# A change to a kernel

A Trainium2 kernel in raw Bass. Each change is traced through the code before it is run; then its result is given, and at the end why.

## The inputs

From the reference program:

~~~python
D_MODEL = 1024
BATCH = 1
SEQ = 256
DEPTH = 1
RET_HEADS = 4
RET_QK_DIM = 128
RET_V_DIM = 256
RET_CHUNK = 128
ROPE_BASE = 10000.0
MOBA_HEADS = 8
MOBA_HEAD_DIM = 128
MOBA_BLOCK = 256
MOBA_TOPK = 3
MOBA_Q_CHUNK = 16
D_FF = 2816
CONV_WIDTH = 3
NORM_EPS = 1e-6
RET_QK = RET_HEADS * RET_QK_DIM
RET_V = RET_HEADS * RET_V_DIM
MOBA_W = MOBA_HEADS * MOBA_HEAD_DIM
IN_SPLITS = (RET_QK, RET_QK, RET_V, RET_V, MOBA_W, MOBA_W, MOBA_W)
D_IN = RET_QK * 2 + RET_V * 2 + MOBA_W * 3
kernel_name = "hybrid_retention_moba_convffn"
_drawn_inputs = setup_inputs
def setup_inputs(seed: int = 0) -> dict:
    key = jax.random.key(seed)
    ks = jax.random.split(key, 18)
    f32 = jnp.float32
    def nrm(k, shape, fan_in):
        return jax.random.normal(k, shape, f32) * (fan_in ** -0.5)
    def gain(k, shape):
        return 1.0 + 0.02 * jax.random.normal(k, shape, f32)
    def small(k, shape):
        return 0.02 * jax.random.normal(k, shape, f32)
    L = DEPTH
    return {
        "x": jax.random.normal(ks[0], (BATCH, SEQ, D_MODEL), f32),
        "attn_norm": gain(ks[1], (L, D_MODEL)),
        "w_in": nrm(ks[2], (L, D_MODEL, D_IN), D_MODEL),
        "ret_norm_gain": gain(ks[3], (L, RET_V)),
        "ret_norm_bias": small(ks[4], (L, RET_V)),
        "moba_q_gain": gain(ks[5], (L, MOBA_HEAD_DIM)),
        "moba_k_gain": gain(ks[6], (L, MOBA_HEAD_DIM)),
        "w_ret_o": nrm(ks[7], (L, RET_V, D_MODEL), RET_V),
        "w_moba_o": nrm(ks[8], (L, MOBA_W, D_MODEL), MOBA_W),
        "w_gate": nrm(ks[9], (L, D_MODEL, 2 * D_MODEL), D_MODEL),
        "b_gate": small(ks[10], (L, 2 * D_MODEL)),
        "w_out": nrm(ks[11], (L, D_MODEL, D_MODEL), D_MODEL),
        "ffn_norm": gain(ks[12], (L, D_MODEL)),
        "w_up": nrm(ks[13], (L, D_MODEL, 2 * D_FF), D_MODEL),
        "conv_w": nrm(ks[14], (L, CONV_WIDTH, 2 * D_FF), CONV_WIDTH),
        "conv_b": small(ks[15], (L, 2 * D_FF)),
        "w_down": nrm(ks[16], (L, D_FF, D_MODEL), D_FF),
    }
def setup_inputs(seed=0):
    import zlib
    import numpy as np
    out = dict(_drawn_inputs(seed))
    spreads = {}
    factors = {'attn_norm': 3.532,
     'ret_norm_gain': 8.0,
     'ret_norm_bias': 8.0,
     'moba_q_gain': 8.0,
     'moba_k_gain': 8.0,
     'b_gate': 8.0,
     'ffn_norm': 12.365,
     'conv_b': 12.013}
    for name, (base, spread) in spreads.items():
        noise = np.random.default_rng([zlib.crc32(name.encode()), seed]).standard_normal(out[name].shape)
        drawn = base * np.exp(spread * noise) if base else spread * noise
        out[name] = __import__('jax').numpy.asarray(drawn.astype(out[name].dtype))
    for name, factor in factors.items():
        out[name] = (out[name] * factor).astype(out[name].dtype)
    return out
~~~

## The kernel

This version passes the check below. Parts that the changes do not touch are left out, as marked.

~~~python
import math
import numpy as np
import concourse.bass as bass
from concourse import mybir
from contextlib import ExitStack
P = 128
SEQ, D = 256, 1024
NT = SEQ // P
KT = D // P
RET_HEADS, RET_QK, RET_V = 4, 128, 256
MOBA_HEADS, HEAD = 8, 128
D_FF = 2816
EPS = 1e-6
BLOCK_COLS = 512
HALF_ELEMS = 2048
SLOTS = 4
UP_COLS = 256
UP_BLOCKS = D_FF // UP_COLS
DOWN_HALVES = D_FF // P // 2
WARM_UP = 17, 6
QK_SCALE = 1.0 / math.sqrt(HEAD)
MASKED = -3.0e38
(V_R0, V_R1, Q_R, K_R, G_R0, G_R1, Q_M0, Q_M1, K_M0, K_M1, V_M0, V_M1,
 GATE_R0, GATE_R1, RET_O0, RET_O1, GATE_M0, GATE_M1, MOBA_O0, MOBA_O1,
 OUT0, OUT1, UP0) = range(23)
DOWN_FIRST_HALF = 2 * (UP0 + UP_BLOCKS)
HALVES = DOWN_FIRST_HALF + DOWN_HALVES
UNITS = {}
for _name, _count in (("h", 4), ("ret_scores", 4), ("ret_out", 4), ("q_m0", 2), ("ret_t0", 2),
                      ("q_m1", 2), ("ret_t1", 2), ("k_m0", 2), ("k_m1", 2), ("scores0", 4), ("scores1", 4),
                      ("probs0", 4), ("moba_out0", 2), ("probs1", 4), ("moba_out1", 2), ("h2", 4)):
    UNITS[_name] = (sum(c for _, c in UNITS.values()), _count)
def unit(name, j):
    return UNITS[name][0] + j
COL_Q_GAIN, COL_K_GAIN, COL_RET_GAIN, COL_RET_BIAS, COL_GATE_BIAS, COL_CONV = 0, 1, 2, 10, 18, 34
CONV_COLS = 16 * UP_BLOCKS
COLS = COL_CONV + CONV_COLS
def hybrid_layer(nc, x, weights, gain_rows, cols, ident_in, mask_in, rotary_in, decay_in, out):
    f32 = mybir.dt.float32
    f32r = mybir.dt.float32r
    ALU = mybir.AluOpType
    ACT = mybir.ActivationFunctionType
    x_view = x.rearrange("(t p) d -> p t d", p=P)
    out_view = out.rearrange("(t p) d -> p t d", p=P)
    with ExitStack() as ctx:
        def sb(name, shape, dt=f32):
            return ctx.enter_context(nc.sbuf_tensor(name, shape, dt))
        def sem(name):
            return ctx.enter_context(nc.semaphore(name))
        raw = [sb(f"w_raw{r}", [P, HALF_ELEMS]) for r in range(SLOTS)]
        w_hi = [sb(f"w_hi{r}", [P, HALF_ELEMS], f32r) for r in range(SLOTS)]
        w_lo = [sb(f"w_lo{r}", [P, HALF_ELEMS], f32r) for r in range(SLOTS)]
        h_hi = sb("h_hi", [P, KT, SEQ], f32r)
        h_lo = sb("h_lo", [P, KT, SEQ], f32r)
        a_hi = sb("a_hi", [P, D_FF // P, SEQ], f32r)
        a_lo = sb("a_lo", [P, D_FF // P, SEQ], f32r)
        area = sb("area", [P, 8192])
        xs = sb("xs", [P, 2048])
        ys = sb("ys", [P, 2048])
        ident = sb("ident", [P, P])
        mask = sb("mask", [P, 2 * P])
        col = sb("col", [P, COLS])
        ss_x = sb("ss_x", [P, 2])
        inv_x = sb("inv_x", [P, 2])
# ... lines 65 to 84 left out
        v_r = area[:, 4096:6144].rearrange("p (t d) -> p t d", t=NT)
# ... lines 86 to 90 left out
        gain_row = area[:, 5120:6144]
        PAD = 2
        u_in = area[:, 0:2 * 4 * (PAD + SEQ)].rearrange("p (b m s) -> p b m s", b=2, m=4)
        conv = area[:, 2064:2064 + 2048].rearrange("p (b m s) -> p b m s", b=2, m=4)
        discard = a_hi[:, 2 * KT:2 * KT + 4, :].rearrange("p k (i c) -> p (k i) c", c=P)
        prod = area[:, 6144:7168].rearrange("p (b m s) -> p b m s", b=2, m=2)
        x_tok = xs[:, :].rearrange("p (t d) -> p t d", t=NT)
        y_tok = ys[:, :].rearrange("p (t d) -> p t d", t=NT)
        qn = xs[:, :].rearrange("p (b t d) -> p b t d", b=2, t=NT)
        ret_probs = xs[:, 0:1536].rearrange("p (h s) -> p h s", h=4)
        probs = [xs[:, 0:1536].rearrange("p (h s) -> p h s", h=4),
                 ys[:, 0:1536].rearrange("p (h s) -> p h s", h=4)]
        merged = ys[:, :].rearrange("p (k s) -> p k s", k=KT)
        bank = [ctx.enter_context(nc.psum_tensor(f"bank{i}", [P, 512], f32)) for i in range(8)]
        raw_loaded = [sem(f"raw_loaded{r}") for r in range(SLOTS)]
        raw_start = sem("raw_start")
        hi_ready = sem("hi_ready")
        lo_ready = sem("lo_ready")
        piece_hi = sem("piece_hi")
        piece_lo = sem("piece_lo")
        half_used = sem("half_used")
        bank_read = [sem(f"bank_read{s}") for s in range(2)]
        unit_made = sem("unit_made")
        unit_read = [sem(f"unit_read{k}") for k in range(4)]
        x_loaded = [sem(f"x_loaded{t}") for t in range(NT)]
        gain_loaded = sem("gain_loaded")
        ident_loaded = sem("ident_loaded")
        rotary_loaded = sem("rotary_loaded")
        tables_loaded = sem("tables_loaded")
        x_again = sem("x_again")
        gain2_loaded = sem("gain2_loaded")
        zeros_ready = sem("zeros_ready")
        sums_x = [sem(f"sums_x{t}") for t in range(NT)]
        inv_x_ready = sem("inv_x_ready")
        xn_ready = sem("xn_ready")
        h_hi_ready = sem("h_hi_ready")
        rot_ready = sem("rot_ready")
        gn_stats_ready = sem("gn_stats_ready")
        gn_rstd_ready = sem("gn_rstd_ready")
        sums_qk = sem("sums_qk")
# ... lines 131 to 156 left out
        pool_step = sem("pool_step")
        def ubank(u):
            return bank[4 + u % 4]
        def wait_unit_read(eng, u):
            eng.wait_ge(unit_read[u % 4], u // 4 + 1)
        def wait_bank_read(eng, b, j):
            eng.wait_ge(bank_read[b % 2], 2 * (b // 2) + j + 1)
        def block_bank(b, j):
            return bank[2 * (b % 2) + j]
        block = ctx.enter_context(nc.Block())
        @block.sync
        def _(sp):
            for t in range(NT):
                sp.dma_start(x_tok[:, t, :], x_view[:, t, :]).then_inc(x_loaded[t], 16)
            for c in range(2):
                part = slice(c * HALF_ELEMS // 2, (c + 1) * HALF_ELEMS // 2)
                sp.dma_start(raw[0][:, part], weights[0, :, part]).then_inc(raw_loaded[0] if c else raw_start, 16)
            for r in range(1, SLOTS):
                sp.dma_start(raw[r][:, :], weights[r]).then_inc(raw_loaded[r], 16)
            ROUNDS = (HALVES - SLOTS) // SLOTS
            with sp.Fori(0, ROUNDS) as i:
                for r in range(SLOTS):
                    sp.wait_ge(lo_ready, i * SLOTS + (r + 1))
                    sp.dma_start(raw[r][:, :], weights[i * SLOTS + (r + SLOTS)]).then_inc(raw_loaded[r], 16)
            for n in range(SLOTS * (ROUNDS + 1), HALVES):
                sp.wait_ge(lo_ready, n - SLOTS + 1)
                sp.dma_start(raw[n % SLOTS][:, :], weights[n]).then_inc(raw_loaded[n % SLOTS], 16)
            for t in range(NT):
                for n in range(2):
                    sp.wait_ge(out_ready, 2 * t + n + 1)
                    sp.dma_start(out_view[:, t, 512 * n:512 * n + 512],
                                 y_tok[:, t, 512 * n:512 * n + 512]).then_inc(stored, 16)
            sp.wait_ge(stored, 16 * 4)
        @block.gpsimd
        def _(pool):
            done = [0]
            def step(ins):
                done[0] += 1
                ins.then_inc(pool_step, 1)
                pool.wait_ge(pool_step, done[0])
            def inv_sqrt(dst, src, factor, width):
                step(nc.gpsimd.tensor_scalar(dst, src, factor, EPS, ALU.mult, ALU.add))
                return nc.gpsimd.tensor_tensor(dst, dst, neg_half[:, 0:width], ALU.pow)
            step(nc.gpsimd.memset(neg_half[:, :], -0.5))
            for t in range(NT):
                pool.wait_ge(sums_x[t], 1)
                inv_sqrt(inv_x[:, t:t + 1], ss_x[:, t:t + 1], 1.0 / D, 1).then_inc(inv_x_ready, 1)
            pool.wait_ge(gn_stats_ready, 1)
            inv_sqrt(gn_rstd[:, :], gn_mv[:, :, 1], 1.0, 8).then_inc(gn_rstd_ready, 1)
            for q in range(4):
                pool.wait_ge(sums_qk, 2 * (q + 1))
                inv_sqrt(inv_qk[:, q, :], ss_qk[:, q, :], 1.0 / HEAD, 8).then_inc(inv_qk_ready, 1)
            pool.wait_ge(unit_made, unit("probs0", 3) + 1)
            pool.dma_start(x_tok, x_view).then_inc(x_again, 16)
            pool.dma_start(gain_row, gain_rows[1:2, :].partition_broadcast(P)).then_inc(gain2_loaded, 16)
            pool.wait_ge(sums_x2, 2)
            step(nc.gpsimd.tensor_scalar(inv_x2[:, :], ss_x2[:, 0:NT], 1.0 / D, EPS, ALU.mult, ALU.add))
            for t in range(NT):
                pool.wait_ge(sums_x2, 3 + t)
                step(nc.gpsimd.tensor_scalar(inv_x2[:, t:t + 1], ss_x2[:, NT + t:NT + t + 1], 1.0 / D,
                                             inv_x2[:, t:t + 1], ALU.mult, ALU.add))
                nc.gpsimd.tensor_tensor(inv_x2[:, t:t + 1], inv_x2[:, t:t + 1], neg_half[:, 0:1], ALU.pow)\
                    .then_inc(inv_x2_ready, 1)
        @block.tensor
        def _(pe):
            mm = nc.tensor.matmul
            def wait_bank_free(b):
                if b >= 2:
                    wait_bank_read(pe, b - 2, 1)
            def start_unit(name, j):
                u = unit(name, j)
                if u >= 4:
                    wait_unit_read(pe, u - 4)
                return ubank(u)
            def token_half(out_banks, n, tiles, first, last, order=None, chunk0=None, before=None):
                hi = w_hi[n % SLOTS][:, :].rearrange("p (k c) -> p k c", k=4)
                lo = w_lo[n % SLOTS][:, :].rearrange("p (k c) -> p k c", k=4)
                pairs = order or [(kk, t) for kk in range(4) for t in range(NT)]
                for kk, t in pairs:
                    if before and t == 0:
                        before(kk)
                    k = tiles[kk]
                    s_hi = h_hi[:, k, P * t:P * t + P]
                    s_lo = h_lo[:, k, P * t:P * t + P]
                    o = out_banks[t][:, :]
                    mm(o, s_hi, hi[:, kk, :], start=(first and kk == 0), stop=False)
                    mm(o, s_hi, lo[:, kk, :], start=False, stop=False)
                    ins = mm(o, s_lo, hi[:, kk, :], start=False, stop=(last and kk == 3))
                    if chunk0 is not None and (kk, t) == (3, 0):
                        ins.then_inc(chunk0, 1)
                return ins
            def token_block(b):
                for h in range(2):
                    n = 2 * b + h
                    def quarter_split(kk):
                        if h == 0 and kk == 2:
                            h_transposes(1)
                        if kk < 3:
                            pe.wait_ge(piece_lo, 3 * n + kk + 1)
                        else:
                            pe.wait_ge(lo_ready, n + 1)
                    if b == 0:
                        for t in range(NT):
                            wait_unit_read(pe, unit("h", 2 * h + t))
                    else:
                        pe.wait_ge(lo_ready, n + 1)
                    if h == 0:
                        wait_bank_free(b)
                    token_half([block_bank(b, t) for t in range(NT)], n, range(4 * h, 4 * h + 4), h == 0, h == 1,
                               before=quarter_split if b == 0 else None).then_inc(half_used, 1)
            def channel_half(banks, slot, r_hi, r_lo, h):
                hi = w_hi[slot][:, :].rearrange("p (k c) -> p k c", k=4)
                lo = w_lo[slot][:, :].rearrange("p (k c) -> p k c", k=4)
                for m in range(4):
                    o = banks[m // 2][:, SEQ * (m % 2):SEQ * (m % 2) + SEQ]
                    for kk in range(4):
                        k = 4 * h + kk
                        s_hi, s_lo = hi[:, kk, P * m:P * m + P], lo[:, kk, P * m:P * m + P]
                        mm(o, s_hi, r_hi[:, k, :], start=(k == 0 and m % 2 == 0), stop=False)
                        mm(o, s_hi, r_lo[:, k, :], start=False, stop=False)
                        ins = mm(o, s_lo, r_hi[:, k, :], start=False, stop=(k == KT - 1 and m % 2 == 1))
                return ins
            def channel_block(b, r_hi, r_lo):
                for h in range(2):
                    n = 2 * b + h
                    pe.wait_ge(lo_ready, n + 1)
                    if h == 0:
                        wait_bank_free(b)
                    channel_half([block_bank(b, 0), block_bank(b, 1)], n % SLOTS, r_hi, r_lo, h)\
                        .then_inc(half_used, 1)
            def transposes(name, j, pieces):
                o = start_unit(name, j)
                for c, piece in enumerate(pieces):
                    ins = nc.tensor.transpose(o[:, P * c:P * c + P], piece, ident[:, :])
                ins.then_inc(unit_made, 1)
            def head_transposes(name, b, src):
                for t in range(NT):
                    wait_bank_read(pe, b, t)
                    transposes(name, t, [src[:, t, P * h:P * h + P] for h in range(4)])
            pe.wait_ge(zeros_ready, 1)
            def keep_warm(count):
                for _ in range(count):
                    mm(bank[7][:, :], w_lo[SLOTS - 1][:, 0:P], w_lo[SLOTS - 1][:, 0:512], start=True, stop=True)
            keep_warm(WARM_UP[0])
            pe.wait_ge(ident_loaded, 16)
            def h_transposes(kh):
                for t in range(NT):
                    pe.wait_ge(xn_ready, 2 * kh + t + 1)
                    transposes("h", 2 * kh + t, [y_tok[:, t, P * k:P * k + P] for k in range(4 * kh, 4 * kh + 4)])
            def tail_ret_scores():
                for h in range(RET_HEADS):
                    if h == 0:
                        pe.wait_ge(rot_ready, 4)
                    o = start_unit("ret_scores", h)
                    mm(o[:, 0:SEQ], kr_t[:, h, 0:P], qr_t[:, h, :], start=True, stop=False)
                    mm(o[:, SEQ:SEQ + P], kr_t[:, h, P:SEQ], qr_t[:, h, P:SEQ], start=False, stop=True)\
                        .then_inc(unit_made, 1)
            def tail_ret_out():
                wait_bank_read(pe, V_R0, 1)
                wait_bank_read(pe, V_R1, 1)
                for h in range(RET_HEADS):
                    wait_unit_read(pe, unit("ret_scores", h))
                    o = start_unit("ret_out", h)
                    v0, v1 = (v_r[:, t, RET_V * h:RET_V * h + RET_V] for t in range(NT))
# ... lines 321 to 344 left out
            def tail_moba_out(g):
# ... lines 346 to 348 left out
                for j in range(2):
                    o = start_unit(f"moba_out{g}", j)
                    for i in range(2):
                        h = 4 * g + 2 * j + i
                        wait_unit_read(pe, unit(f"probs{g}", 2 * j + i))
                        v0, v1 = (v_m[:, t, HEAD * h:HEAD * h + HEAD] for t in range(NT))
                        mm(o[:, SEQ * i:SEQ * i + SEQ], v0, probs_t[:, h, 0:SEQ], start=(i == 0), stop=False)
                        ins = mm(o[:, SEQ * i + P:SEQ * i + SEQ], v1, probs_t[:, h, SEQ:SEQ + P],
                                 start=False, stop=(i == 1))
                    ins.then_inc(unit_made, 1)
            h_transposes(0)
            keep_warm(WARM_UP[1])
            token_block(V_R0)
            token_block(V_R1)
            channel_block(Q_R, h_hi, h_lo)
            channel_block(K_R, h_hi, h_lo)
            channel_block(G_R0, h_hi, h_lo)
# ... lines 366 to 423 left out
            for j in range(DOWN_HALVES):
# ... lines 425 to 445 left out
                if not last:
                    ins.then_inc(half_used, 1)
        @block.scalar
        def _(act):
            A = nc.scalar.activation
            nc.scalar.preload_act_table(ACT.Square)
            act.dma_start(ident[:, :], ident_in).then_inc(ident_loaded, 16)
            act.dma_start(gain_row, gain_rows[0:1, :].partition_broadcast(P)).then_inc(gain_loaded, 16)
            def split(n, r=None, count=None):
                r = n % SLOTS if r is None else r
                act.wait_ge(raw_loaded[r], 16 * (n // SLOTS + 1) if count is None else count)
                if not isinstance(n, int) or n >= SLOTS:
                    act.wait_ge(half_used, n - (SLOTS - 1))
                A(w_hi[r][:, :], raw[r][:, :], ACT.Copy).then_inc(hi_ready, 1)
            def split_quarter(n, q):
                if n == 0 and q == 0:
                    act.wait_ge(raw_start, 16)
                elif q == (2 if n == 0 else 0):
                    act.wait_ge(raw_loaded[n], 16)
                c = slice(512 * q, 512 * q + 512)
                A(w_hi[n][:, c], raw[n][:, c], ACT.Copy).then_inc(piece_hi, 1)
            def h_read(j):
                kh, t = divmod(j, 2)
                act.wait_ge(unit_made, unit("h", j) + 1)
                A(h_hi[:, 4 * kh:4 * kh + 4, P * t:P * t + P],
                  ubank(unit("h", j))[:, :].rearrange("p (k s) -> p k s", k=4), ACT.Copy).then_inc(h_hi_ready, 1)
            act.wait_ge(x_loaded[0], 16)
            A(y_tok[:, 0, :], x_tok[:, 0, :], ACT.Square, accum_out=ss_x[:, 0:1]).then_inc(sums_x[0], 1)
            act.dma_start(rotary, rotary_in).then_inc(rotary_loaded, 16)
            split_quarter(0, 0)
            h_read(0)
            h_read(1)
            split_quarter(0, 1)
            split_quarter(0, 2)
            h_read(2)
            split_quarter(0, 3)
            h_read(3)
            for q in range(4):
                split_quarter(1, q)
            act.dma_start(decay, decay_in).then_inc(tables_loaded, 16)
            act.dma_start(mask[:, :], mask_in).then_inc(tables_loaded, 16)
            act.dma_start(col[:, :], cols).then_inc(tables_loaded, 16)
            for n in range(2, SLOTS):
                split(n)
            act.wait_ge(tables_loaded, 48)
            def copy_block(b, dst):
                for t in range(NT):
                    act.wait_ge(half_used, 2 * b + 2)
                    A(dst(t), block_bank(b, t)[:, :], ACT.Copy).then_inc(bank_read[b % 2], 1)
            def head_read(name, dst, gain):
                for t in range(NT):
                    u = unit(name, t)
                    act.wait_ge(unit_made, u + 1)
                    A(dst[:, :, P * t:P * t + P], ubank(u)[:, :].rearrange("p (h s) -> p h s", h=4),
                      ACT.Identity, scale=col[:, gain:gain + 1]).then_inc(unit_read[u % 4], 1)
            def silu_gates(b):
                act.wait_ge(half_used, 2 * b + 2)
                for j in range(2):
                    k = 4 * (b - G_R0) + 2 * j
                    A(g_t[:, k:k + 2, :], block_bank(b, j)[:, :].rearrange("p (m s) -> p m s", m=2), ACT.Silu)\
                        .then_inc(bank_read[b % 2], 1)
            def square_heads(b):
                act.wait_ge(half_used, 2 * b + 2)
                if b > Q_M0:
                    act.wait_ge(sums_qk, 2 * (b - Q_M0))
                for t in range(NT):
                    for h in range(4):
                        ins = A(discard[:, 4 * t + h, :], block_bank(b, t)[:, HEAD * h:HEAD * h + HEAD], ACT.Square,
                                accum_out=ss_qk[:, b - Q_M0, 4 * t + h:4 * t + h + 1])
                    ins.then_inc(sums_qk, 1)
# ... lines 516 to 526 left out
            def ret_read(g):
                for j in range(2):
                    u = unit(f"ret_t{g}", j)
                    act.wait_ge(unit_made, u + 1)
                    for i in range(2):
                        k = 4 * g + 2 * j + i
                        ins = A(ret_t[:, k, :], ubank(u)[:, SEQ * i:SEQ * i + SEQ], ACT.Identity,
                                scale=col[:, COL_RET_GAIN + k:COL_RET_GAIN + k + 1],
                                bias=col[:, COL_RET_BIAS + k:COL_RET_BIAS + k + 1])
                    ins.then_inc(unit_read[u % 4], 1)
                for j in range(2 * g, 2 * g + 2):
                    act.wait_ge(ret_gated, j + 1)
                    A(a_hi[:, 2 * j:2 * j + 2, :], ret_t[:, 2 * j:2 * j + 2, :], ACT.Copy).then_inc(ret_hi_ready, 1)
            def exps(g):
                act.wait_ge(neg_max_ready, g + 1)
                for j in range(4):
                    for c, (lo_c, hi_c) in enumerate(((0, P), (P, P + SEQ))):
                        i = 8 * g + 2 * j + c
                        ins = A(probs[g][:, j, lo_c:hi_c], probs[g][:, j, lo_c:hi_c], ACT.Exp, scale=QK_SCALE,
                                bias=neg_max[:, i:i + 1], accum_out=row_sum[:, i:i + 1])
                ins.then_inc(exp_done, 1)
# ... lines 548 to 564 left out
            def square_x2(b):
                for t in range(NT):
                    c = 512 * (b - OUT0)
                    wait_bank_read(act, b, t)
                    A(y_tok[:, t, c:c + 512], x_tok[:, t, c:c + 512], ACT.Square,
                      accum_out=ss_x2[:, 2 * (b - OUT0) + t:2 * (b - OUT0) + t + 1]).then_inc(sums_x2, 1)
            def h2_high():
                for j in (0, 2, 1, 3):
                    t, kh = divmod(j, 2)
                    u = unit("h2", j)
                    act.wait_ge(unit_made, u + 1)
                    A(h_hi[:, 4 * kh:4 * kh + 4, P * t:P * t + P],
                      ubank(u)[:, :].rearrange("p (k s) -> p k s", k=4), ACT.Copy).then_inc(h2_hi_ready[kh], 1)
            first = {
                V_R0: lambda: copy_block(V_R0, lambda t: v_r[:, t, 0:512]),
                V_R1: lambda: copy_block(V_R1, lambda t: v_r[:, t, 512:1024]),
                G_R0: lambda: silu_gates(G_R0), G_R1: lambda: silu_gates(G_R1),
                Q_M0: lambda: square_heads(Q_M0),
                Q_M1: lambda: (head_read("q_m0", qm_t[:, 0:4], COL_Q_GAIN), square_heads(Q_M1)),
# ... lines 584 to 594 left out
                OUT0: lambda: square_x2(OUT0), OUT1: lambda: (square_x2(OUT1), h2_high()),
            }
            second = {
                Q_M1: lambda: ret_read(0), K_M0: lambda: ret_read(1),
                V_M1: lambda: exps(0),
                GATE_R0: lambda: sigmoid_gates(GATE_R0, GATE_R0, 0),
                GATE_R1: lambda: probs_read(0),
# ... lines 602 to 624 left out
            def up_high(jj, k, ready):
                act.wait_ge(prod_ready, ready)
                A(a_hi[:, k, :], prod[:, jj, :, :], ACT.Copy).then_inc(a_hi_ready, 1)
# ... lines 628 to 644 left out
        def _(dve):
# ... lines 646 to 649 left out
            def step(ins):
                done[0] += 1
                ins.then_inc(dve_step, 1)
                dve.wait_ge(dve_step, done[0])
            def split(n, r=None):
                r = n % SLOTS if r is None else r
                dve.wait_ge(hi_ready, n - 1)
                tt(w_lo[r][:, :], raw[r][:, :], w_hi[r][:, :].bitcast(f32), ALU.subtract).then_inc(lo_ready, 1)
            def split_quarter(n, q):
                dve.wait_ge(piece_hi, 4 * n + q + 1)
                c = slice(512 * q, 512 * q + 512)
                tt(w_lo[n][:, c], raw[n][:, c], w_hi[n][:, c].bitcast(f32), ALU.subtract)\
                    .then_inc(piece_lo if q < 3 else lo_ready, 1)
            def normalise(c, t):
                if c == 0:
                    dve.wait_ge(inv_x_ready, t + 1)
                stt(out=y_tok[:, t, 512 * c:512 * c + 512], in0=x_tok[:, t, 512 * c:512 * c + 512],
                    scalar=inv_x[:, t:t + 1], in1=gain_row[:, 512 * c:512 * c + 512],
                    op0=ALU.mult, op1=ALU.mult).then_inc(xn_ready, 1)
            def h_rest(j):
                kh, t = divmod(j, 2)
                u = unit("h", j)
                dve.wait_ge(h_hi_ready, j + 1)
                part = (slice(None), slice(4 * kh, 4 * kh + 4), slice(P * t, P * t + P))
                tt(h_lo[part], ubank(u)[:, :].rearrange("p (k s) -> p k s", k=4), h_hi[part].bitcast(f32),
                   ALU.subtract).then_inc(unit_read[u % 4], 1)
            nc.vector.memset(w_lo[SLOTS - 1][:, 0:512].bitcast(f32), 0.0).then_inc(zeros_ready, 1)
            dve.wait_ge(x_loaded[1], 16)
            nc.vector.tensor_tensor_reduce(out=y_tok[:, 1, :], in0=x_tok[:, 1, :], in1=x_tok[:, 1, :], scale=1.0,
                                           scalar=0.0, op0=ALU.mult, op1=ALU.add,
                                           accum_out=ss_x[:, 1:2]).then_inc(sums_x[1], 1)
            dve.wait_ge(gain_loaded, 16)
            for job, *args in ((normalise, 0, 0), (normalise, 0, 1), (split_quarter, 0, 0),
                               (h_rest, 0), (h_rest, 1), (normalise, 1, 0), (split_quarter, 0, 1), (normalise, 1, 1),
                               (split_quarter, 0, 2), (h_rest, 2), (split_quarter, 0, 3), (h_rest, 3),
                               (split_quarter, 1, 0), (split_quarter, 1, 1), (split_quarter, 1, 2),
                               (split_quarter, 1, 3)):
                job(*args)
            for n in range(2, SLOTS):
                split(n)
            dve.wait_ge(rotary_loaded, 16)
            dve.wait_ge(tables_loaded, 48)
            def rotate(b):
                dve.wait_ge(half_used, 2 * b + 2)
                half = RET_QK // 2
                tmp = xs[:, 0:512].rearrange("p (h s) -> p h s", h=2)
                def spread(table, a, z):
                    return table[a:z, :].unsqueeze(1).broadcast_to([z - a, 2, SEQ])
# ... lines 698 to 732 left out
            def qk_norm(b):
                q = b - Q_M0
                dve.wait_ge(inv_qk_ready, q + 1)
                if q >= 2:
                    dve.wait_ge(unit_made, unit(f"q_m{q - 2}", 1) + 1)
                for t in range(NT):
                    tt(qn[:, q % 2, t].rearrange("p (h d) -> p h d", h=4),
                       block_bank(b, t)[:, :].rearrange("p (h d) -> p h d", h=4),
                       inv_qk[:, q, 4 * t:4 * t + 4].unsqueeze(2).broadcast_to([P, 4, HEAD]), ALU.mult)\
                        .then_inc(bank_read[b % 2], 1)
            def ret_gate(g):
                for j in range(2 * g, 2 * g + 2):
                    wait_unit_read(dve, unit(f"ret_t{g}", j % 2))
                    k = slice(2 * j, 2 * j + 2)
                    tt(ret_t[:, k, :], ret_t[:, k, :], g_t[:, k, :], ALU.mult).then_inc(ret_gated, 1)
            def ret_low(g):
                for j in range(2 * g, 2 * g + 2):
                    k = slice(2 * j, 2 * j + 2)
                    dve.wait_ge(ret_hi_ready, j + 1)
                    tt(a_lo[:, k, :], ret_t[:, k, :], a_hi[:, k, :].bitcast(f32), ALU.subtract).then_inc(ret_split, 1)
# ... lines 753 to 811 left out
            def residual(b):
                for t in range(NT):
                    if b == OUT0:
                        dve.wait_ge(half_used, 2 * OUT0 + 3)
                        dve.wait_ge(x_again, 16)
                    elif t == 0:
                        dve.wait_ge(out_chunk0, 1)
                    else:
                        dve.wait_ge(half_used, 2 * OUT0 + 4)
                    c = 512 * (b - OUT0)
                    tt(x_tok[:, t, c:c + 512], block_bank(b, t)[:, :], x_tok[:, t, c:c + 512], ALU.add)\
                        .then_inc(bank_read[b % 2], 1)
            def norm2():
# ... lines 825 to 838 left out
                for jj in range(2):
                    nc.vector.memset(u_in[:, jj, :, 0:PAD], 0.0).then_inc(prod_ready, 1)
                dve.wait_ge(prod_ready, 2)
            first = {
# ... lines 843 to 847 left out
                OUT0: lambda: residual(OUT0), OUT1: lambda: (residual(OUT1), norm2()),
            }
            second = {
                G_R1: group_norm,
                Q_M0: lambda: qk_norm(Q_M0), Q_M1: lambda: (qk_norm(Q_M1), ret_gate(0), ret_low(0)),
                K_M0: lambda: (qk_norm(K_M0), ret_gate(1), ret_low(1)),
                K_M1: lambda: qk_norm(K_M1),
# ... lines 855 to 908 left out
def _block_halves(w, columns):
    m = w[:, columns].reshape(2, 4, P, BLOCK_COLS).transpose(0, 2, 1, 3)
    return [m[0].reshape(P, HALF_ELEMS), m[1].reshape(P, HALF_ELEMS)]
def _columns(v):
    return v.reshape(-1, P).T
# ... lines 914 to 943 left out
    return rotary, decay, mask, np.eye(P, dtype=np.float32)
def kernel(x, attn_norm, w_in, ret_norm_gain, ret_norm_bias, moba_q_gain, moba_k_gain, w_ret_o, w_moba_o,
# ... lines 946 to 951 left out
    rotary, decay, mask, eye = _tables()
    arrays = {
        "x": a["x"][0],
        "weights": _pack_weights(*(a[n][0] for n in ("w_in", "w_gate", "w_ret_o", "w_moba_o", "w_out", "w_up",
                                                     "w_down"))),
        "gain_rows": np.stack([a["attn_norm"][0], a["ffn_norm"][0]]),
        "cols": np.concatenate([_columns(a["moba_q_gain"][0]), _columns(a["moba_k_gain"][0]),
                                _columns(a["ret_norm_gain"][0]), _columns(a["ret_norm_bias"][0]),
                                _columns(a["b_gate"][0]), conv_cols], 1),
# ... lines 961 to 964 left out
    args = [nc.dram_tensor(k, v.shape, mybir.dt.from_np(v.dtype), kind="ExternalInput").ap()
            for k, v in arrays.items()]
    out = nc.dram_tensor("out_dram", (SEQ, D), mybir.dt.float32, kind="ExternalOutput").ap()
# ... lines 968 to 971 left out
~~~

## The check

Each version is built for the chip and then run in the instruction-level simulator with its race detector on. The run must end, and the outputs must be finite and agree with the reference within bounds. A version can fail by a data race, a semaphore race, a deadlock, NaN or inf, wrong values, a read of memory that it has not written, or a refusal by the build. The simulator fills memory that was never written with NaN and refuses most reads of bytes that still belong to an earlier tile. The race detector takes semaphore waits and drains, with what follows from them, as order. Queue order serves between TensorE's matmuls and transposes, except in the row-tile case below; on another engine it does not order a compute instruction's write after an earlier compute instruction's read, whatever the distance. It also counts as data races, when nothing orders them, two engines on one PSUM bank and 32-partition quadrant, reads included; two matmuls from different row tiles of one tiling mode into one bank and quadrant; and two Pool instructions in which different Q7 cores both read or both write the same 16 partitions, the cores being counted from each operand's start partition. A wait on an engine's compute instruction covers its earlier compute instructions. Most reads of SBUF or PSUM bytes last written under another tensor's name are refused, padding included.

## Change 1, to the kernel above

~~~diff
--- before.py
+++ after.py
@@ -17,7 +17,7 @@
 UP_COLS = 256
 UP_BLOCKS = D_FF // UP_COLS
 DOWN_HALVES = D_FF // P // 2
-WARM_UP = 17, 6
+WARM_UP = 8
 QK_SCALE = 1.0 / math.sqrt(HEAD)
 MASKED = -3.0e38
 (V_R0, V_R1, Q_R, K_R, G_R0, G_R1, Q_M0, Q_M1, K_M0, K_M1, V_M0, V_M1,
@@ -26,7 +26,7 @@
 DOWN_FIRST_HALF = 2 * (UP0 + UP_BLOCKS)
 HALVES = DOWN_FIRST_HALF + DOWN_HALVES
 UNITS = {}
-for _name, _count in (("h", 4), ("ret_scores", 4), ("ret_out", 4), ("q_m0", 2), ("ret_t0", 2),
+for _name, _count in (("inv_row", 1), ("ret_scores", 4), ("ret_out", 4), ("q_m0", 2), ("ret_t0", 2),
                       ("q_m1", 2), ("ret_t1", 2), ("k_m0", 2), ("k_m1", 2), ("scores0", 4), ("scores1", 4),
                       ("probs0", 4), ("moba_out0", 2), ("probs1", 4), ("moba_out1", 2), ("h2", 4)):
     UNITS[_name] = (sum(c for _, c in UNITS.values()), _count)
@@ -35,7 +35,7 @@
 COL_Q_GAIN, COL_K_GAIN, COL_RET_GAIN, COL_RET_BIAS, COL_GATE_BIAS, COL_CONV = 0, 1, 2, 10, 18, 34
 CONV_COLS = 16 * UP_BLOCKS
 COLS = COL_CONV + CONV_COLS
-def hybrid_layer(nc, x, weights, gain_rows, cols, ident_in, mask_in, rotary_in, decay_in, out):
+def hybrid_layer(nc, x, x_chan, weights, gain_row_in, gain_cols, cols, ident_in, mask_in, rotary_in, decay_in, out):
     f32 = mybir.dt.float32
     f32r = mybir.dt.float32r
     ALU = mybir.AluOpType
@@ -50,6 +50,7 @@
         raw = [sb(f"w_raw{r}", [P, HALF_ELEMS]) for r in range(SLOTS)]
         w_hi = [sb(f"w_hi{r}", [P, HALF_ELEMS], f32r) for r in range(SLOTS)]
         w_lo = [sb(f"w_lo{r}", [P, HALF_ELEMS], f32r) for r in range(SLOTS)]
+        gain_col = sb("gain_col", [P, KT])
         h_hi = sb("h_hi", [P, KT, SEQ], f32r)
         h_lo = sb("h_lo", [P, KT, SEQ], f32r)
         a_hi = sb("a_hi", [P, D_FF // P, SEQ], f32r)
@@ -92,9 +93,14 @@
         PAD = 2
         u_in = area[:, 0:2 * 4 * (PAD + SEQ)].rearrange("p (b m s) -> p b m s", b=2, m=4)
         conv = area[:, 2064:2064 + 2048].rearrange("p (b m s) -> p b m s", b=2, m=4)
+        xg_hi, xg_lo = a_hi[:, 0:KT, :], a_lo[:, 0:KT, :]
+        square_out = a_hi[:, 2 * KT:2 * KT + 4, :].rearrange("p k s -> p (k s)")
+        square_out2 = a_lo[:, 2 * KT:2 * KT + 4, :].rearrange("p k s -> p (k s)")
         discard = a_hi[:, 2 * KT:2 * KT + 4, :].rearrange("p k (i c) -> p (k i) c", c=P)
         prod = area[:, 6144:7168].rearrange("p (b m s) -> p b m s", b=2, m=2)
         x_tok = xs[:, :].rearrange("p (t d) -> p t d", t=NT)
+        x_t = xs[:, :].rearrange("p (k s) -> p k s", k=KT)
+        hn_t = area[:, 2048:4096].rearrange("p (k s) -> p k s", k=KT)
         y_tok = ys[:, :].rearrange("p (t d) -> p t d", t=NT)
         qn = xs[:, :].rearrange("p (b t d) -> p b t d", b=2, t=NT)
         ret_probs = xs[:, 0:1536].rearrange("p (h s) -> p h s", h=4)
@@ -104,6 +110,11 @@
         bank = [ctx.enter_context(nc.psum_tensor(f"bank{i}", [P, 512], f32)) for i in range(8)]
         raw_loaded = [sem(f"raw_loaded{r}") for r in range(SLOTS)]
         raw_start = sem("raw_start")
+        x_chan_loaded = [sem(f"x_chan_loaded{c}") for c in range(3)]
+        gain_col_loaded = sem("gain_col_loaded")
+        xg_hi_ready = sem("xg_hi_ready")
+        xg_lo_ready = sem("xg_lo_ready")
+        hn_ready = sem("hn_ready")
         hi_ready = sem("hi_ready")
         lo_ready = sem("lo_ready")
         piece_hi = sem("piece_hi")
@@ -113,7 +124,6 @@
         unit_made = sem("unit_made")
         unit_read = [sem(f"unit_read{k}") for k in range(4)]
         x_loaded = [sem(f"x_loaded{t}") for t in range(NT)]
-        gain_loaded = sem("gain_loaded")
         ident_loaded = sem("ident_loaded")
         rotary_loaded = sem("rotary_loaded")
         tables_loaded = sem("tables_loaded")
@@ -122,8 +132,8 @@
         zeros_ready = sem("zeros_ready")
         sums_x = [sem(f"sums_x{t}") for t in range(NT)]
         inv_x_ready = sem("inv_x_ready")
-        xn_ready = sem("xn_ready")
         h_hi_ready = sem("h_hi_ready")
+        h_ready = sem("h_ready")
         rot_ready = sem("rot_ready")
         gn_stats_ready = sem("gn_stats_ready")
         gn_rstd_ready = sem("gn_rstd_ready")
@@ -166,13 +176,18 @@
         block = ctx.enter_context(nc.Block())
         @block.sync
         def _(sp):
-            for t in range(NT):
-                sp.dma_start(x_tok[:, t, :], x_view[:, t, :]).then_inc(x_loaded[t], 16)
+            def load_x_chan(c, k0, k1):
+                sp.dma_start(xs[:, SEQ * k0:SEQ * k1], x_chan[:, SEQ * k0:SEQ * k1]).then_inc(x_chan_loaded[c], 16)
             for c in range(2):
+                load_x_chan(c, 2 * c, 2 * c + 2)
                 part = slice(c * HALF_ELEMS // 2, (c + 1) * HALF_ELEMS // 2)
                 sp.dma_start(raw[0][:, part], weights[0, :, part]).then_inc(raw_loaded[0] if c else raw_start, 16)
+            load_x_chan(2, 4, KT)
             for r in range(1, SLOTS):
                 sp.dma_start(raw[r][:, :], weights[r]).then_inc(raw_loaded[r], 16)
+                if r == 2:
+                    for t in range(NT):
+                        sp.dma_start(y_tok[:, t, :], x_view[:, t, :]).then_inc(x_loaded[t], 16)
             ROUNDS = (HALVES - SLOTS) // SLOTS
             with sp.Fori(0, ROUNDS) as i:
                 for r in range(SLOTS):
@@ -208,7 +223,7 @@
                 inv_sqrt(inv_qk[:, q, :], ss_qk[:, q, :], 1.0 / HEAD, 8).then_inc(inv_qk_ready, 1)
             pool.wait_ge(unit_made, unit("probs0", 3) + 1)
             pool.dma_start(x_tok, x_view).then_inc(x_again, 16)
-            pool.dma_start(gain_row, gain_rows[1:2, :].partition_broadcast(P)).then_inc(gain2_loaded, 16)
+            pool.dma_start(gain_row, gain_row_in.partition_broadcast(P)).then_inc(gain2_loaded, 16)
             pool.wait_ge(sums_x2, 2)
             step(nc.gpsimd.tensor_scalar(inv_x2[:, :], ss_x2[:, 0:NT], 1.0 / D, EPS, ALU.mult, ALU.add))
             for t in range(NT):
@@ -228,7 +243,7 @@
                 if u >= 4:
                     wait_unit_read(pe, u - 4)
                 return ubank(u)
-            def token_half(out_banks, n, tiles, first, last, order=None, chunk0=None, before=None):
+            def token_half(out_banks, n, tiles, first, last, order=None, chunk0=None, before=None, src=(h_hi, h_lo)):
                 hi = w_hi[n % SLOTS][:, :].rearrange("p (k c) -> p k c", k=4)
                 lo = w_lo[n % SLOTS][:, :].rearrange("p (k c) -> p k c", k=4)
                 pairs = order or [(kk, t) for kk in range(4) for t in range(NT)]
@@ -236,8 +251,7 @@
                     if before and t == 0:
                         before(kk)
                     k = tiles[kk]
-                    s_hi = h_hi[:, k, P * t:P * t + P]
-                    s_lo = h_lo[:, k, P * t:P * t + P]
+                    s_hi, s_lo = (part[:, k, P * t:P * t + P] for part in src)
                     o = out_banks[t][:, :]
                     mm(o, s_hi, hi[:, kk, :], start=(first and kk == 0), stop=False)
                     mm(o, s_hi, lo[:, kk, :], start=False, stop=False)
@@ -245,25 +259,23 @@
                     if chunk0 is not None and (kk, t) == (3, 0):
                         ins.then_inc(chunk0, 1)
                 return ins
-            def token_block(b):
+            def token_block(b, src=(h_hi, h_lo)):
                 for h in range(2):
                     n = 2 * b + h
                     def quarter_split(kk):
-                        if h == 0 and kk == 2:
-                            h_transposes(1)
+                        pe.wait_ge(xg_lo_ready, 4 * h + kk + 1)
                         if kk < 3:
                             pe.wait_ge(piece_lo, 3 * n + kk + 1)
                         else:
                             pe.wait_ge(lo_ready, n + 1)
-                    if b == 0:
-                        for t in range(NT):
-                            wait_unit_read(pe, unit("h", 2 * h + t))
-                    else:
+                    if b > 0:
                         pe.wait_ge(lo_ready, n + 1)
                     if h == 0:
                         wait_bank_free(b)
                     token_half([block_bank(b, t) for t in range(NT)], n, range(4 * h, 4 * h + 4), h == 0, h == 1,
-                               before=quarter_split if b == 0 else None).then_inc(half_used, 1)
+                               before=quarter_split if b == 0 else None, src=src).then_inc(half_used, 1)
+                    if b == V_R1 and h == 0:
+                        inv_rows()
             def channel_half(banks, slot, r_hi, r_lo, h):
                 hi = w_hi[slot][:, :].rearrange("p (k c) -> p k c", k=4)
                 lo = w_lo[slot][:, :].rearrange("p (k c) -> p k c", k=4)
@@ -280,6 +292,8 @@
                 for h in range(2):
                     n = 2 * b + h
                     pe.wait_ge(lo_ready, n + 1)
+                    if b == Q_R:
+                        pe.wait_ge(h_ready, h + 1)
                     if h == 0:
                         wait_bank_free(b)
                     channel_half([block_bank(b, 0), block_bank(b, 1)], n % SLOTS, r_hi, r_lo, h)\
@@ -297,12 +311,15 @@
             def keep_warm(count):
                 for _ in range(count):
                     mm(bank[7][:, :], w_lo[SLOTS - 1][:, 0:P], w_lo[SLOTS - 1][:, 0:512], start=True, stop=True)
-            keep_warm(WARM_UP[0])
-            pe.wait_ge(ident_loaded, 16)
-            def h_transposes(kh):
+            keep_warm(WARM_UP)
+            def inv_rows():
+                pe.wait_ge(ident_loaded, 16)
+                pe.wait_ge(inv_x_ready, NT)
+                o = start_unit("inv_row", 0)
                 for t in range(NT):
-                    pe.wait_ge(xn_ready, 2 * kh + t + 1)
-                    transposes("h", 2 * kh + t, [y_tok[:, t, P * k:P * k + P] for k in range(4 * kh, 4 * kh + 4)])
+                    ins = mm(o[:, P * t:P * t + P], inv_x[:, t:t + 1].broadcast_to([P, P]), ident[:, :],
+                             start=(t == 0), stop=(t == NT - 1))
+                ins.then_inc(unit_made, 1)
             def tail_ret_scores():
                 for h in range(RET_HEADS):
                     if h == 0:
@@ -356,10 +373,8 @@
                         ins = mm(o[:, SEQ * i + P:SEQ * i + SEQ], v1, probs_t[:, h, SEQ:SEQ + P],
                                  start=False, stop=(i == 1))
                     ins.then_inc(unit_made, 1)
-            h_transposes(0)
-            keep_warm(WARM_UP[1])
-            token_block(V_R0)
-            token_block(V_R1)
+            token_block(V_R0, (xg_hi, xg_lo))
+            token_block(V_R1, (xg_hi, xg_lo))
             channel_block(Q_R, h_hi, h_lo)
             channel_block(K_R, h_hi, h_lo)
             channel_block(G_R0, h_hi, h_lo)
@@ -449,8 +464,8 @@
         def _(act):
             A = nc.scalar.activation
             nc.scalar.preload_act_table(ACT.Square)
+            act.dma_start(gain_col[:, :], gain_cols).then_inc(gain_col_loaded, 16)
             act.dma_start(ident[:, :], ident_in).then_inc(ident_loaded, 16)
-            act.dma_start(gain_row, gain_rows[0:1, :].partition_broadcast(P)).then_inc(gain_loaded, 16)
             def split(n, r=None, count=None):
                 r = n % SLOTS if r is None else r
                 act.wait_ge(raw_loaded[r], 16 * (n // SLOTS + 1) if count is None else count)
@@ -464,34 +479,42 @@
                     act.wait_ge(raw_loaded[n], 16)
                 c = slice(512 * q, 512 * q + 512)
                 A(w_hi[n][:, c], raw[n][:, c], ACT.Copy).then_inc(piece_hi, 1)
-            def h_read(j):
-                kh, t = divmod(j, 2)
-                act.wait_ge(unit_made, unit("h", j) + 1)
-                A(h_hi[:, 4 * kh:4 * kh + 4, P * t:P * t + P],
-                  ubank(unit("h", j))[:, :].rearrange("p (k s) -> p k s", k=4), ACT.Copy).then_inc(h_hi_ready, 1)
-            act.wait_ge(x_loaded[0], 16)
-            A(y_tok[:, 0, :], x_tok[:, 0, :], ACT.Square, accum_out=ss_x[:, 0:1]).then_inc(sums_x[0], 1)
+            def xg_high(k):
+                A(xg_hi[:, k, :], x_t[:, k, :], ACT.Identity, scale=gain_col[:, k:k + 1]).then_inc(xg_hi_ready, 1)
+            act.wait_ge(gain_col_loaded, 16)
+            for k in range(KT):
+                if k in (0, 2, 4):
+                    act.wait_ge(x_chan_loaded[k // 2], 16)
+                xg_high(k)
+                split_quarter(k // 4, k % 4)
             act.dma_start(rotary, rotary_in).then_inc(rotary_loaded, 16)
-            split_quarter(0, 0)
-            h_read(0)
-            h_read(1)
-            split_quarter(0, 1)
-            split_quarter(0, 2)
-            h_read(2)
-            split_quarter(0, 3)
-            h_read(3)
-            for q in range(4):
-                split_quarter(1, q)
             act.dma_start(decay, decay_in).then_inc(tables_loaded, 16)
             act.dma_start(mask[:, :], mask_in).then_inc(tables_loaded, 16)
             act.dma_start(col[:, :], cols).then_inc(tables_loaded, 16)
-            for n in range(2, SLOTS):
-                split(n)
+            split(2)
+            act.wait_ge(x_loaded[0], 16)
+            A(square_out, y_tok[:, 0, :], ACT.Square, accum_out=ss_x[:, 0:1]).then_inc(sums_x[0], 1)
+            split(3)
             act.wait_ge(tables_loaded, 48)
+            for t in range(NT):
+                act.wait_ge(inv_x_ready, t + 1)
             def copy_block(b, dst):
                 for t in range(NT):
                     act.wait_ge(half_used, 2 * b + 2)
                     A(dst(t), block_bank(b, t)[:, :], ACT.Copy).then_inc(bank_read[b % 2], 1)
+            def scale_block(b, dst):
+                for t in range(NT):
+                    act.wait_ge(half_used, 2 * b + 2)
+                    A(dst(t), block_bank(b, t)[:, :], ACT.Identity, scale=inv_x[:, t:t + 1])\
+                        .then_inc(bank_read[b % 2], 1)
+            def h_high():
+                for kh in range(2):
+                    k = slice(4 * kh, 4 * kh + 4)
+                    if kh == 0:
+                        act.wait_ge(hn_ready, 1)
+                    else:
+                        wait_unit_read(act, unit("inv_row", 0))
+                    A(h_hi[:, k, :], hn_t[:, k, :], ACT.Copy).then_inc(h_hi_ready, 1)
             def head_read(name, dst, gain):
                 for t in range(NT):
                     u = unit(name, t)
@@ -576,8 +599,8 @@
                     A(h_hi[:, 4 * kh:4 * kh + 4, P * t:P * t + P],
                       ubank(u)[:, :].rearrange("p (k s) -> p k s", k=4), ACT.Copy).then_inc(h2_hi_ready[kh], 1)
             first = {
-                V_R0: lambda: copy_block(V_R0, lambda t: v_r[:, t, 0:512]),
-                V_R1: lambda: copy_block(V_R1, lambda t: v_r[:, t, 512:1024]),
+                V_R0: lambda: scale_block(V_R0, lambda t: v_r[:, t, 0:512]),
+                V_R1: lambda: scale_block(V_R1, lambda t: v_r[:, t, 512:1024]),
                 G_R0: lambda: silu_gates(G_R0), G_R1: lambda: silu_gates(G_R1),
                 Q_M0: lambda: square_heads(Q_M0),
                 Q_M1: lambda: (head_read("q_m0", qm_t[:, 0:4], COL_Q_GAIN), square_heads(Q_M1)),
@@ -595,6 +618,7 @@
                 OUT0: lambda: square_x2(OUT0), OUT1: lambda: (square_x2(OUT1), h2_high()),
             }
             second = {
+                V_R0: h_high,
                 Q_M1: lambda: ret_read(0), K_M0: lambda: ret_read(1),
                 V_M1: lambda: exps(0),
                 GATE_R0: lambda: sigmoid_gates(GATE_R0, GATE_R0, 0),
@@ -660,33 +684,36 @@
                 c = slice(512 * q, 512 * q + 512)
                 tt(w_lo[n][:, c], raw[n][:, c], w_hi[n][:, c].bitcast(f32), ALU.subtract)\
                     .then_inc(piece_lo if q < 3 else lo_ready, 1)
-            def normalise(c, t):
-                if c == 0:
-                    dve.wait_ge(inv_x_ready, t + 1)
-                stt(out=y_tok[:, t, 512 * c:512 * c + 512], in0=x_tok[:, t, 512 * c:512 * c + 512],
-                    scalar=inv_x[:, t:t + 1], in1=gain_row[:, 512 * c:512 * c + 512],
-                    op0=ALU.mult, op1=ALU.mult).then_inc(xn_ready, 1)
-            def h_rest(j):
-                kh, t = divmod(j, 2)
-                u = unit("h", j)
-                dve.wait_ge(h_hi_ready, j + 1)
-                part = (slice(None), slice(4 * kh, 4 * kh + 4), slice(P * t, P * t + P))
-                tt(h_lo[part], ubank(u)[:, :].rearrange("p (k s) -> p k s", k=4), h_hi[part].bitcast(f32),
-                   ALU.subtract).then_inc(unit_read[u % 4], 1)
+            def xg_low(k):
+                dve.wait_ge(xg_hi_ready, k + 1)
+                stt(out=xg_lo[:, k, :], in0=x_t[:, k, :], scalar=gain_col[:, k:k + 1], in1=xg_hi[:, k, :].bitcast(f32),
+                    op0=ALU.mult, op1=ALU.subtract).then_inc(xg_lo_ready, 1)
+            def normalise():
+                u = unit("inv_row", 0)
+                dve.wait_ge(unit_made, u + 1)
+                for k in range(KT):
+                    ins = stt(out=hn_t[:, k, :], in0=x_t[:, k, :], scalar=gain_col[:, k:k + 1], in1=ubank(u)[:, 0:SEQ],
+                              op0=ALU.mult, op1=ALU.mult)
+                    if k == 3:
+                        ins.then_inc(hn_ready, 1)
+                ins.then_inc(unit_read[u % 4], 1)
+                for kh in range(2):
+                    k = slice(4 * kh, 4 * kh + 4)
+                    dve.wait_ge(h_hi_ready, kh + 1)
+                    tt(h_lo[:, k, :], hn_t[:, k, :], h_hi[:, k, :].bitcast(f32), ALU.subtract).then_inc(h_ready, 1)
             nc.vector.memset(w_lo[SLOTS - 1][:, 0:512].bitcast(f32), 0.0).then_inc(zeros_ready, 1)
+            dve.wait_ge(gain_col_loaded, 16)
+            for k in range(KT):
+                if k in (0, 2, 4):
+                    dve.wait_ge(x_chan_loaded[k // 2], 16)
+                xg_low(k)
+                split_quarter(k // 4, k % 4)
+            split(2)
             dve.wait_ge(x_loaded[1], 16)
-            nc.vector.tensor_tensor_reduce(out=y_tok[:, 1, :], in0=x_tok[:, 1, :], in1=x_tok[:, 1, :], scale=1.0,
+            nc.vector.tensor_tensor_reduce(out=square_out2, in0=y_tok[:, 1, :], in1=y_tok[:, 1, :], scale=1.0,
                                            scalar=0.0, op0=ALU.mult, op1=ALU.add,
                                            accum_out=ss_x[:, 1:2]).then_inc(sums_x[1], 1)
-            dve.wait_ge(gain_loaded, 16)
-            for job, *args in ((normalise, 0, 0), (normalise, 0, 1), (split_quarter, 0, 0),
-                               (h_rest, 0), (h_rest, 1), (normalise, 1, 0), (split_quarter, 0, 1), (normalise, 1, 1),
-                               (split_quarter, 0, 2), (h_rest, 2), (split_quarter, 0, 3), (h_rest, 3),
-                               (split_quarter, 1, 0), (split_quarter, 1, 1), (split_quarter, 1, 2),
-                               (split_quarter, 1, 3)):
-                job(*args)
-            for n in range(2, SLOTS):
-                split(n)
+            split(3)
             dve.wait_ge(rotary_loaded, 16)
             dve.wait_ge(tables_loaded, 48)
             def rotate(b):
@@ -848,6 +875,7 @@
                 OUT0: lambda: residual(OUT0), OUT1: lambda: (residual(OUT1), norm2()),
             }
             second = {
+                V_R0: normalise,
                 G_R1: group_norm,
                 Q_M0: lambda: qk_norm(Q_M0), Q_M1: lambda: (qk_norm(Q_M1), ret_gate(0), ret_low(0)),
                 K_M0: lambda: (qk_norm(K_M0), ret_gate(1), ret_low(1)),
@@ -952,9 +980,11 @@
     rotary, decay, mask, eye = _tables()
     arrays = {
         "x": a["x"][0],
+        "x_chan": a["x"][0].T.reshape(KT, P, SEQ).transpose(1, 0, 2).reshape(P, KT * SEQ),
         "weights": _pack_weights(*(a[n][0] for n in ("w_in", "w_gate", "w_ret_o", "w_moba_o", "w_out", "w_up",
                                                      "w_down"))),
-        "gain_rows": np.stack([a["attn_norm"][0], a["ffn_norm"][0]]),
+        "gain_row": a["ffn_norm"],
+        "gain_cols": _columns(a["attn_norm"][0]),
         "cols": np.concatenate([_columns(a["moba_q_gain"][0]), _columns(a["moba_k_gain"][0]),
                                 _columns(a["ret_norm_gain"][0]), _columns(a["ret_norm_bias"][0]),
                                 _columns(a["b_gate"][0]), conv_cols], 1),
~~~

### Trace

**1. The diff, hunk by hunk.**
- `WARM_UP` becomes 8: one warm-up burst into `bank[7]` instead of two (17 and 6).
- `UNITS`: `("h", 4)` becomes `("inv_row", 1)`, so every later unit index drops by 3.
- Arguments and host arrays: `x_chan`, `gain_row_in`, `gain_cols`.
- New tensor `gain_col` [128, 8]. New views `xg_hi`, `xg_lo`, `square_out`, `square_out2` (in `a_hi`, `a_lo`), `x_t` (`xs`) and `hn_t` (`area` 2048:4096).
- Semaphores: `x_chan_loaded`, `gain_col_loaded`, `xg_hi_ready`, `xg_lo_ready`, `hn_ready`, `h_ready` added; `gain_loaded` and `xn_ready` removed.
- sync: channel-major x goes to `xs`, token-major x to `ys`.
- gpsimd: the second gain row comes from `gain_row_in`.
- tensor: `src` for `token_half`, `inv_rows`, `h_ready` waits at Q_R; `h_transposes` and its waits removed.
- scalar: `xg_high`, `scale_block`, `h_high`; `h_read` removed; `split(2)` and `split(3)` placed around the Square.
- vector: `xg_low`, a new `normalise`; `h_rest` removed; `split(2)` and `split(3)` placed around the sum of squares.

**2. Unit numbering.** `inv_row` is 0, `ret_scores` 1 to 4, `ret_out` 5 to 8, `q_m0` 9 and 10; the last, `h2`, is 41 to 44. Banks are 4 + u % 4. Does unit 4 overwrite bank 4 while `inv_row` is being read? `start_unit` waits for `unit_read[0]` >= 1, which the last `stt` of `normalise` increments. Units 1 to 3 take banks 5 to 7 with no wait; bank 7 was last written by `keep_warm`, also on TensorE, whose queue order serves. The shift is consistent in the printed lines.

**3. The inverse row.** `mm(o[:, P*t:P*t+P], inv_x[:, t:t+1].broadcast_to([P, P]), ident, ...)` computes lhsT.T @ rhs, so each output row n holds `inv_x[n, t]`. Both operands are fp32 in SBUF. The Trainium skill's PSUM page says `first_mm` clears the bits of the whole bank × quadrants; t = 0 does so, and t = 1 writes other columns whose bits are clear, so it overwrites. Columns 0:256 hold both token tiles. The waits for `ident_loaded` and `inv_x_ready` >= 2 cover the inputs.

**4. V blocks from the unscaled product.** `xg_high(k)` and `xg_low(k)` write `a_hi[:, k]` and `a_lo[:, k]`, k = 0..7. At half h, kk, `quarter_split` waits for `xg_lo_ready` >= 4h + kk + 1: 1 on the first trip, 5 at h = 1, kk = 0, 8 on the last. The `xg_low` increment follows `xg_hi_ready`, so both parts are covered. V_R1 comes after those waits on the same engine. `scale_block` multiplies by `inv_x[:, t]` per token partition, and ACT has already waited for `inv_x_ready` 1 and 2. The mathematics agrees.

**5. Does `ret_read` overwrite `xg_hi` too soon?** It writes `a_hi` 0:8 after later ACT waits on `half_used` well past 4, which follow PE's V_R1 reads. `ret_low` is on DVE, behind its own `half_used` waits for later blocks. Both are ordered.

**6. `hn_t` and `h`.** `h_high` kh = 0 waits for `hn_ready` 1 (k = 0..3 done), kh = 1 for `unit_read[0]` 1 (k = 7 done). DVE waits for `h_hi_ready` 1 and 2 before the subtraction, so its own writes of `hn_t` are covered through ACT. PE at Q_R waits for `h_ready` 1 and 2. Who else owns `area` 2048:4096 lies partly in lines left out; no guess is made.

**7. `xs` and `ys`.** `rotate` writes `tmp = xs[:, 0:512]` after `half_used` >= 6; PE's Q_R halves follow `h_ready`, which follows the last `x_t` reads on DVE. ACT's reads are covered by `xg_hi_ready` 8. `y_tok[:, 0]` is read by ACT after `x_loaded[0]` and `y_tok[:, 1]` by DVE after `x_loaded[1]`. Each buffer keeps its own tensor name.

**8. Cycle check.** `inv_rows` runs after V_R1's first half, n = 2, which needs `lo_ready` >= 3. That comes from `split(2)`: `lo_ready` counts 1 for half 0, 2 for half 1 and 3 for half 2. Pool needs `sums_x[0]` from ACT and `sums_x[1]` from DVE. DVE's `split(2)` needs `hi_ready` 1, ACT's first full split. None of these waits on PE, so the prologue ends.

**9. Step 8's last fact bears on the removed waits.** `keep_warm` reads `w_lo[SLOTS - 1][:, 0:P]` and `[:, 0:512]`, that is `w_lo[3]`, after `zeros_ready`. DVE later writes all of `w_lo[3]` in `split(3)`: `tt(w_lo[r][:, :], ...)`. What orders that write after PE's reads?
- Before the change, `h_rest` waited for `h_hi_ready`, which followed `h_read`'s wait on `unit_made`, which PE raised in transposes after the warm-up. `h_rest(2)` needed unit 2, made after the second burst too. The old `split(3)` stood behind that.
- After the change, DVE's waits before `split(3)` are `gain_col_loaded`, `x_chan_loaded`, `xg_hi_ready` 1..8, `piece_hi` 1..8, `hi_ready` 1, `x_loaded[1]`, and `hi_ready` 2.
- `hi_ready` 2 comes from ACT's `split(3)`. ACT had waited only for `gain_col_loaded`, `x_chan_loaded`, `raw_start`, `raw_loaded`, `tables_loaded` at most later, and `x_loaded[0]`. The `half_used` wait applies only for n >= 4. ACT's `inv_x_ready` wait comes after `split(3)`.
- The DMAs filling `raw[3]`, `xs` and `ys` are issued by sync with no wait on PE.

PE's first increment is `half_used` from V_R0, and nothing in that list consumes it. The order exists in one direction only: memset, then PE's reads. The eight reads and the DVE write are unordered.

**10. Could elapsed time close it?** The write comes after 8 weight quarters and two larger splits, so the reads have probably finished by then. Time is not order: the race detector takes waits and drains, and none connects the two. The bytes shared are columns 0:512 of `w_lo[3]` in all 128 partitions.

**11. Remaining operands.** `square_out` and `square_out2` are 1024 elements each in `a_hi` and `a_lo` 16:20, 4-byte f32r, with fp32 accumulators. `discard` rewrites the former after ACT's `inv_x_ready` wait, which follows `sums_x[0]`. `normalise` has one PSUM input, which VectorE permits.

**12. Weighing.** The numbers look right and no cycle shows. The fault that stands is step 9: the removed `h_rest` waits were the only path by which DVE learned that the warm-up had finished, and it is missing on every schedule. The unseen use of `area` is only a possibility. The forecast is a data race on `w_lo[3]` between the `keep_warm` reads and DVE's `split(3)`.

Verdict before the run: it fails with a data race (chance of passing: 5 in 100).

### Result

The version failed with a data race.

~~~text
RaceCondition: Single-core race (core 0)
WRITE(w_lo3) without proper synchronization with prior op READ(w_lo3) which is PE instruction #8, but this WRITE is only synchronized with PE instructions through #0.
Prior Instruction I-176 :  PE Matmult out=[dt.float32@bank7_set:[[512, 128], [1, 512]]] in=[dt.float32r@w_lo3_set:[[2048, 128], [1, 512]], dt.float32r@w_lo3_set:[[2048, 128], [1, 128]]] start_tensor_calc=True stop_tensor_calc=True tile_size=(128, 128) tile_position=(0, 0) 
Current Instruction I-3368 : DVE TensorTensor wait:S[hi_ready]>=2 out=[dt.float32r@w_lo3_set:[[2048, 128], [1, 2048]]] in=[dt.float32@w_raw3_set:[[2048, 128], [1, 2048]], dt.float32@w_hi3_set:[[2048, 128], [1, 2048]]] op=AluOpType.subtract  update:S[lo_ready]++1
~~~

## Trying a fix

Step 9 of the trace found this. PE instruction #8, the `bank7` matmul reading `w_lo3`, belongs to `keep_warm`; the DVE write behind `hi_ready` >= 2 is `split(3)`, synchronized only through #0. DVE needs a wait on any later PE increment; `half_used` 1 already supplies one.

~~~diff
--- before.py
+++ after.py
@@ -714,4 +714,5 @@
                                            scalar=0.0, op0=ALU.mult, op1=ALU.add,
                                            accum_out=ss_x[:, 1:2]).then_inc(sums_x[1], 1)
+            dve.wait_ge(half_used, 1)
             split(3)
             dve.wait_ge(rotary_loaded, 16)
~~~

The first `half_used` increment sits on a TensorE instruction behind all eight `keep_warm` matmuls, so the wait covers their reads. That half needs `xg_lo_ready` 4, `piece_lo` 3 and `lo_ready` 1, all produced on DVE before the new wait, so no cycle arises. Later increments come from the same engine in order. The remaining risk is a hidden second fault, most likely the unseen owners of `area` 2048:4096 under `hn_t`. Chance of passing: 86 in 100.

The patched version passed the check.

The pass confirms that the first `half_used` increment orders the `keep_warm` reads before `split(3)` and closes no cycle; the patched version was not run on a chip. The wait cures the fault, with more order than needed: `split(3)` now also waits for the 24 matmuls of V_R0's first half, and its overlap with them is given up. An increment on the last warm-up matmul, awaited at the same place, would be narrower.

## Why change 1 failed

The deciding rule is the check's: only waits and drains, with what follows from them, order a write after another engine's read. Before the change ACT's `h_read` waits on `unit_made` protected these lines too, since the `hi_ready` increments behind them carried the order to DVE.

On a chip an early write would spoil only the warm-up products in bank 7. No printed line reads them, and `ret_scores` 2, the first unit there, begins with `start=True`. By the printed code only the checker objects.

The trace in hindsight. Step 9 decided it: it listed the waits before `split(3)` and found none that reaches PE. Step 12 is false in "the removed `h_rest` waits were the only path": the removed `h_read` waits on ACT were a second one, since ACT's `split(2)` and `split(3)` followed them. Step 12's doubt about `area` rested on left-out lines. The patched version keeps that layout and passes, which settles the doubt for the simulator. The same pass bears out the orderings of steps 2 to 8 there, among them the unit numbering and the absence of a cycle. Step 3 is false in "each output row n holds `inv_x[n, t]`": with `ident` as the moving operand it is column n of the tile that holds `inv_x[n, t]`, the same in every partition, which is the layout `normalise` needs.

To carry over. When a change removes a job whose waits also carried order for others, as `h_read` and `h_rest` did here, trace for each later overwrite of a borrowed buffer which remaining wait covers its last reader on another engine. Include warm-up reads whose results are thrown away.
